# MLP down projection rewritten as a one-level Strassen–Winograd product, with a DRAM scratch pool and a new final layer-norm tail

A Trainium2 kernel in Tile, reviewed for correctness before it was run.

## The reference

~~~python
import jax
import jax.numpy as jnp
from jax import lax
import numpy as np
D_MODEL = 1024
BATCH = 1
SEQ = 512
DEPTH = 1
Q_BLOCK = 128
LN_EPS = 1e-5
GLA_HEADS = 4
GLA_DK = 48
GLA_DV = 96
GLA_GATE_RANK = 16
GLA_TAU = 16.0
GLA_CHUNK = 64
DSA_HEADS = 5
DSA_DH = 64
DSA_LATENT = 128
IDX_HEADS = 8
IDX_DIM = 64
DSA_TOPK_MAX = 256
SB_HEADS = 5
SB_DH = 64
GLA_WIDTH = GLA_HEADS * GLA_DV
DSA_WIDTH = DSA_HEADS * DSA_DH
SB_WIDTH = SB_HEADS * SB_DH
MIX_WIDTH = GLA_WIDTH + DSA_WIDTH + SB_WIDTH
MEM_TOKENS = 256
MEM_HEADS = 4
MEM_DH = D_MODEL // MEM_HEADS
D_FF = 4 * D_MODEL
ALPHA = (2.0 * DEPTH) ** 0.25
BETA = (8.0 * DEPTH) ** -0.25
ALIBI_SLOPES = tuple(2.0 ** (-8.0 * (i + 1) / DSA_HEADS) for i in range(DSA_HEADS))
COL_SIZES = (
    GLA_HEADS * GLA_DK,
    GLA_HEADS * GLA_DK,
    GLA_WIDTH,
    GLA_GATE_RANK,
    GLA_WIDTH,
    DSA_WIDTH,
    DSA_DH,
    DSA_LATENT,
    IDX_HEADS * IDX_DIM,
    IDX_DIM,
    IDX_HEADS,
    SB_WIDTH,
    SB_WIDTH,
    SB_WIDTH,
)
P_IN = sum(COL_SIZES)
SPLIT_POINTS = tuple(int(v) for v in np.cumsum(COL_SIZES)[:-1])
kernel_name = 'hybrid_gla_dsa_stickbreaking_deepnorm'
def layer_norm(x, g, b):
    xf = x.astype(jnp.float32)
    mu = jnp.mean(xf, axis=-1, keepdims=True)
    var = jnp.mean(jnp.square(xf - mu), axis=-1, keepdims=True)
    return ((xf - mu) * lax.rsqrt(var + LN_EPS) * g + b).astype(x.dtype)
def gla_mixer(q, k, v, gate_lr, g, gate_w2, gate_b, norm_g):
    B, L = q.shape[0], q.shape[1]
    H, dk, dv, C = GLA_HEADS, GLA_DK, GLA_DV, GLA_CHUNK
    N = L // C
    f32 = jnp.float32
    log_a = jax.nn.log_sigmoid((gate_lr @ gate_w2 + gate_b).astype(f32)) / GLA_TAU
    log_a = log_a.reshape(B, N, C, H, dk)
    qf = q.astype(f32).reshape(B, N, C, H, dk) * (dk ** -0.5)
    kf = k.astype(f32).reshape(B, N, C, H, dk)
    vf = v.astype(f32).reshape(B, N, C, H, dv)
    bcum = jnp.cumsum(log_a, axis=2)
    b_last = bcum[:, :, -1]
    q_t = qf * jnp.exp(bcum)
    k_t = kf * jnp.exp(-bcum)
    k_end = kf * jnp.exp(b_last[:, :, None] - bcum)
    causal = jnp.tril(jnp.ones((C, C), dtype=bool))
    scores = jnp.einsum('bnchd,bnshd->bnhcs', q_t, k_t)
    scores = jnp.where(causal, scores, 0.0)
    o_intra = jnp.einsum('bnhcs,bnshv->bnchv', scores, vf)
    dS = jnp.einsum('bnchd,bnchv->nbhdv', k_end, vf)
    decay = jnp.exp(jnp.moveaxis(b_last, 1, 0))
    def step(S, inp):
        dS_n, dec_n = inp
        return dec_n[..., None] * S + dS_n, S
    S0 = jnp.zeros((B, H, dk, dv), f32)
    _, S_prev = lax.scan(step, S0, (dS, decay))
    o_inter = jnp.einsum('bnchd,nbhdv->bnchv', q_t, S_prev)
    o = (o_intra + o_inter).reshape(B, L, H, dv)
    o = o * lax.rsqrt(jnp.mean(jnp.square(o), axis=-1, keepdims=True) + LN_EPS) * norm_g
    o = o * jax.nn.silu(g.astype(f32))
    return o.reshape(B, L, H * dv).astype(q.dtype)
def dsa_mixer(q, k_sh, v_lat, iq, ik, iw, w_uv):
    B, L = q.shape[0], q.shape[1]
    f32 = jnp.float32
    topk = min(DSA_TOPK_MAX, L // 4)
    nb = L // Q_BLOCK
    key_pos = jnp.arange(L)
    kv = jnp.concatenate([k_sh, v_lat], axis=-1)
    slopes = jnp.asarray(ALIBI_SLOPES, f32)
    idx_scale = (IDX_HEADS ** -0.5) * (IDX_DIM ** -0.5)
    def block(i):
        t0 = i * Q_BLOCK
        qb = lax.dynamic_slice_in_dim(q, t0, Q_BLOCK, axis=1)
        iqb = lax.dynamic_slice_in_dim(iq, t0, Q_BLOCK, axis=1)
        iwb = lax.dynamic_slice_in_dim(iw, t0, Q_BLOCK, axis=1)
        qpos = t0 + jnp.arange(Q_BLOCK)
        causal = key_pos[None, :] <= qpos[:, None]
        rel = jax.nn.relu(jnp.einsum('bthd,bsd->bths', iqb, ik).astype(f32))
        isc = jnp.einsum('bths,bth->bts', rel, iwb.astype(f32)) * idx_scale
        isc = jnp.where(causal[None], isc, -jnp.inf)
        _, idx = lax.top_k(isc, topk)
        valid = idx <= qpos[None, :, None]
        sel = jax.vmap(lambda a, j: a[j])(kv, idx)
        k_sel = sel[..., :DSA_DH]
        v_sel = sel[..., DSA_DH:]
        dist = (qpos[None, :, None] - idx).astype(f32)
        s = jnp.einsum('bthd,btkd->bhtk', qb, k_sel).astype(f32) * (DSA_DH ** -0.5)
        s = s - slopes[None, :, None, None] * dist[:, None]
        s = jnp.where(valid[:, None], s, -jnp.inf)
        p = jax.nn.softmax(s, axis=-1).astype(v_sel.dtype)
        o_lat = jnp.einsum('bhtk,btkc->bthc', p, v_sel)
        o = jnp.einsum('bthc,hcd->bthd', o_lat, w_uv)
        return o.reshape(B, Q_BLOCK, DSA_WIDTH)
    out = lax.map(block, jnp.arange(nb))
    return jnp.moveaxis(out, 0, 1).reshape(B, L, DSA_WIDTH)
def sb_mixer(q, k, v):
    B, L = q.shape[0], q.shape[1]
    f32 = jnp.float32
    nb = L // Q_BLOCK
    key_pos = jnp.arange(L)
    def block(i):
        t0 = i * Q_BLOCK
        qb = lax.dynamic_slice_in_dim(q, t0, Q_BLOCK, axis=1)
        qpos = t0 + jnp.arange(Q_BLOCK)
        strict = key_pos[None, :] < qpos[:, None]
        z = jnp.einsum('bthd,bshd->bhts', qb, k).astype(f32) * (SB_DH ** -0.5)
        log_1mb = jnp.where(strict, jax.nn.log_sigmoid(-z), 0.0)
        rev = lax.cumsum(log_1mb, axis=3, reverse=True)
        suffix = jnp.concatenate([rev[..., 1:], jnp.zeros_like(rev[..., :1])], axis=-1)
        w = jnp.where(strict, jnp.exp(jax.nn.log_sigmoid(z) + suffix), 0.0)
        o = jnp.einsum('bhts,bshd->bthd', w.astype(v.dtype), v)
        return o.reshape(B, Q_BLOCK, SB_WIDTH)
    out = lax.map(block, jnp.arange(nb))
    return jnp.moveaxis(out, 0, 1).reshape(B, L, SB_WIDTH)
def hybrid_mixer(h, w_in, gate_w2, gate_b, gla_norm_g, w_uv, w_out):
    B, L = h.shape[0], h.shape[1]
    proj = h @ w_in
    (gq, gk, gv, glr, gg, dq, dk, dv, iq, ik, iw, sq, sk, sv) = jnp.split(proj, SPLIT_POINTS, axis=-1)
    o_gla = gla_mixer(gq.reshape(B, L, GLA_HEADS, GLA_DK), gk.reshape(B, L, GLA_HEADS, GLA_DK),
                      gv.reshape(B, L, GLA_HEADS, GLA_DV), glr, gg.reshape(B, L, GLA_HEADS, GLA_DV),
                      gate_w2, gate_b, gla_norm_g)
    o_dsa = dsa_mixer(dq.reshape(B, L, DSA_HEADS, DSA_DH), dk, dv,
                      iq.reshape(B, L, IDX_HEADS, IDX_DIM), ik, iw, w_uv)
    o_sb = sb_mixer(sq.reshape(B, L, SB_HEADS, SB_DH), sk.reshape(B, L, SB_HEADS, SB_DH),
                    sv.reshape(B, L, SB_HEADS, SB_DH))
    o = jnp.concatenate([o_gla, o_dsa, o_sb], axis=-1)
    return o @ w_out
def mem_attn(h, mem, w_q, w_kv, w_o):
    B, L = h.shape[0], h.shape[1]
    M = mem.shape[1]
    q = (h @ w_q).reshape(B, L, MEM_HEADS, MEM_DH)
    kv = mem @ w_kv
    k = kv[..., :D_MODEL].reshape(B, M, MEM_HEADS, MEM_DH)
    v = kv[..., D_MODEL:].reshape(B, M, MEM_HEADS, MEM_DH)
    s = jnp.einsum('blhd,bmhd->bhlm', q, k).astype(jnp.float32) * (MEM_DH ** -0.5)
    p = jax.nn.softmax(s, axis=-1).astype(v.dtype)
    o = jnp.einsum('bhlm,bmhd->blhd', p, v).reshape(B, L, D_MODEL)
    return o @ w_o
def sq_relu_mlp(h, w_up, b_up, w_down, b_down):
    u = jax.nn.relu(h @ w_up + b_up)
    return (u * u) @ w_down + b_down
def setup_inputs(seed: int = 0) -> dict:
    key = jax.random.key(seed)
    ks = jax.random.split(key, 26)
    f32 = jnp.float32
    def nrm(k, shape, scale):
        return jax.random.normal(k, shape, f32) * scale
    def gain(k, shape):
        return 1.0 + 0.02 * jax.random.normal(k, shape, f32)
    return {
        'x': nrm(ks[0], (BATCH, SEQ, D_MODEL), 1.0),
        'mem': nrm(ks[1], (BATCH, MEM_TOKENS, D_MODEL), 1.0),
        'ln_in_g': gain(ks[2], (D_MODEL,)),
        'ln_in_b': nrm(ks[3], (D_MODEL,), 0.02),
        'w_in': nrm(ks[4], (DEPTH, D_MODEL, P_IN), D_MODEL ** -0.5),
        'gla_gate_w2': nrm(ks[5], (DEPTH, GLA_GATE_RANK, GLA_HEADS * GLA_DK), GLA_GATE_RANK ** -0.5),
        'gla_gate_b': nrm(ks[6], (DEPTH, GLA_HEADS * GLA_DK), 0.1),
        'gla_norm_g': gain(ks[7], (DEPTH, GLA_DV)),
        'dsa_w_uv': nrm(ks[8], (DEPTH, DSA_HEADS, DSA_LATENT, DSA_DH), DSA_LATENT ** -0.5),
        'w_out': nrm(ks[9], (DEPTH, MIX_WIDTH, D_MODEL), BETA * MIX_WIDTH ** -0.5),
        'ln_mix_g': gain(ks[10], (DEPTH, D_MODEL)),
        'ln_mix_b': nrm(ks[11], (DEPTH, D_MODEL), 0.02),
        'w_mem_q': nrm(ks[12], (DEPTH, D_MODEL, D_MODEL), D_MODEL ** -0.5),
        'w_mem_kv': nrm(ks[13], (DEPTH, D_MODEL, 2 * D_MODEL), D_MODEL ** -0.5),
        'w_mem_o': nrm(ks[14], (DEPTH, D_MODEL, D_MODEL), BETA * D_MODEL ** -0.5),
        'ln_mem_g': gain(ks[15], (DEPTH, D_MODEL)),
        'ln_mem_b': nrm(ks[16], (DEPTH, D_MODEL), 0.02),
        'w_up': nrm(ks[17], (DEPTH, D_MODEL, D_FF), D_MODEL ** -0.5),
        'b_up': nrm(ks[18], (DEPTH, D_FF), 0.02),
        'w_down': nrm(ks[19], (DEPTH, D_FF, D_MODEL), BETA * D_FF ** -0.5),
        'b_down': nrm(ks[20], (DEPTH, D_MODEL), 0.02),
        'ln_ffn_g': gain(ks[21], (DEPTH, D_MODEL)),
        'ln_ffn_b': nrm(ks[22], (DEPTH, D_MODEL), 0.02),
    }
def reference(x, mem, ln_in_g, ln_in_b, w_in, gla_gate_w2, gla_gate_b, gla_norm_g, dsa_w_uv,
              w_out, ln_mix_g, ln_mix_b, w_mem_q, w_mem_kv, w_mem_o, ln_mem_g, ln_mem_b,
              w_up, b_up, w_down, b_down, ln_ffn_g, ln_ffn_b):
    h = layer_norm(x, ln_in_g, ln_in_b)
    for l in range(DEPTH):
        f = hybrid_mixer(h, w_in[l], gla_gate_w2[l], gla_gate_b[l], gla_norm_g[l], dsa_w_uv[l], w_out[l])
        h = layer_norm(ALPHA * h + f, ln_mix_g[l], ln_mix_b[l])
        f = mem_attn(h, mem, w_mem_q[l], w_mem_kv[l], w_mem_o[l])
        h = layer_norm(ALPHA * h + f, ln_mem_g[l], ln_mem_b[l])
        f = sq_relu_mlp(h, w_up[l], b_up[l], w_down[l], b_down[l])
        h = layer_norm(ALPHA * h + f, ln_ffn_g[l], ln_ffn_b[l])
    return h
_drawn_inputs = setup_inputs
def setup_inputs(seed=0):
    import zlib
    import numpy as np
    out = dict(_drawn_inputs(seed))
    spreads = {}
    factors = {'gla_gate_w2': 2.975,
     'gla_gate_b': 6.794,
     'gla_norm_g': 27.625,
     'ln_mix_g': 2.798,
     'ln_mix_b': 2.715,
     'ln_mem_g': 2.742,
     'ln_mem_b': 2.719,
     'b_up': 4.617,
     'b_down': 18.842,
     'ln_ffn_g': 7.531,
     'ln_ffn_b': 7.757}
    for name, (base, spread) in spreads.items():
        noise = np.random.default_rng([zlib.crc32(name.encode()), seed]).standard_normal(out[name].shape)
        drawn = base * np.exp(spread * noise) if base else spread * noise
        out[name] = jnp.asarray(drawn.astype(out[name].dtype))
    for name, factor in factors.items():
        out[name] = (out[name] * factor).astype(out[name].dtype)
    return out
~~~

## The kernel before

This version passed the check below.

Parts that the change does not touch are left out, as marked.

~~~python
from contextlib import ExitStack
import numpy as np
import concourse.bass as bass
import concourse.tile as tile
from concourse import mybir
from concourse._compat import with_exitstack
F32 = mybir.dt.float32
F32R = mybir.dt.float32r
U32 = mybir.dt.uint32
AF = mybir.ActivationFunctionType
OP = mybir.AluOpType
AX = mybir.AxisListType
PSUM = bass.MemoryType.PSUM
T, D = 512, 1024
NT, NK = T // 128, D // 128
EPS = 1e-5
ALPHA = 2.0 ** 0.25
GLA_H, GLA_DK, GLA_DV, TAU = 4, 48, 96, 16.0
DSA_H, IDX_H, SB_H = 5, 8, 5
SLOPES = [2.0 ** (-8.0 * (i + 1) / DSA_H) for i in range(DSA_H)]
IDX_SCALE = (IDX_H ** -0.5) * (64 ** -0.5)
TOPK = 128
MEM, MEM_H = 256, 4
DFF = 4096
C_GQ, C_GK, C_GV, C_GLR, C_GG = 0, 192, 384, 768, 784
C_DQ, C_DK, C_DV, C_IQ, C_IK, C_IW = 1168, 1488, 1552, 1680, 2192, 2256
C_SQ, C_SK, C_SV = 2264, 2584, 2904
MASKED, TAKEN = -1e30, -3e38
class View:
# ... lines 30 to 37 left out
    def to_broadcast(self, shape):
        return self._then(np.broadcast_to(self.ids, shape), "to_broadcast", shape)
    def reshape(self, *free):
        shape = self.ids.shape
        names = [f"d{i}" for i in range(max(len(shape) - 1, len(free)))]
# ... lines 43 to 78 left out
class VTile:
    def __init__(self, pool, shape, dtype, name):
        self.pool, self.shape, self.dtype, self.name = pool, shape, dtype, name
        self.width = int(np.prod(shape[1:]))
        self.whole = pool.psum
        self.got = None
        self.accesses = []
        self.ops = []
        self.end = 0.0
    def place(self):
        if self.got is None:
            p = self.pool
            self.got = p.real.tile(self.shape, self.dtype, name=self.name, tag=p.tag or self.name)
        return self.got
class VPool:
    def __init__(self, real, tag, bufs, psum=False):
        self.real, self.tag, self.bufs, self.psum = real, tag, bufs, psum
        self.free = [0.0] * (bufs or 0)
        self.load = None
    def tile(self, shape, dtype, name):
        t = VTile(self, shape, dtype, name)
        n = shape[0] * t.width
        return View(t, np.arange(n).reshape(shape))
class Engine:
    def __init__(self, prog, name):
        self._prog, self._name = prog, name
    def __getattr__(self, method):
        return lambda *a, **k: self._prog.record(self._name, method, a, k)
class Op:
    __slots__ = ("ways", "deps", "tiles", "prio", "rank", "after", "left", "ready", "end", "nbytes", "slack", "took", "ahead", "start")
class Program:
    LAG = {"tensor": {"tensor": 0.0, "vector": 200.0, "scalar": 200.0, "gpsimd": 225.0, "sync": 225.0},
           "vector": {"tensor": 260.0, "vector": 127.0, "scalar": 128.0, "gpsimd": 155.0, "sync": 150.0},
           "scalar": {"tensor": 280.0, "vector": 131.0, "scalar": 150.0, "gpsimd": 180.0, "sync": 150.0},
           "gpsimd": {"tensor": 200.0, "vector": 75.0, "scalar": 85.0, "gpsimd": 110.0, "sync": 100.0}}
    ENGINES = ("tensor", "vector", "scalar", "gpsimd", "sync")
    def __init__(self, nc):
        self.nc = nc
        self.ops = []
        self.clock, self.pace, self.ahead = 0.0, 1.0, 1e9
        for e in self.ENGINES:
            setattr(self, e, Engine(self, e))
    def record(self, engine, method, args, kwargs):
        self.either((engine, method, args, kwargs))
    def either(self, *ways, slack=0.0):
        op = Op()
        op.prio, op.slack, op.nbytes, op.ahead = self.clock, slack, 0, self.ahead
        self.clock += self.pace
        _, method, args, kwargs = ways[0]
        outs = [kwargs["out"] if "out" in kwargs else args[0]]
        if kwargs.get("accum_out") is not None:
            outs.append(kwargs["accum_out"])
        views = [a for a in list(args) + list(kwargs.values()) if isinstance(a, View)]
        writes = [v for v in outs if isinstance(v, View)]
        reads = [v for v in views if not any(v is w for w in writes)]
        if method == "copy_predicated":
            reads.append(writes[0])
        i = len(self.ops)
        op.deps, op.tiles = set(), []
        for v, w in [(v, False) for v in reads] + [(v, True) for v in writes]:
            t = v.root
            rows, cols = v.region()
            for j, jw, jr, jc in t.accesses:
                if j != i and (w or jw) and rows & jr and cols & jc:
                    op.deps.add(j)
            if w:
                t.accesses = [a for a in t.accesses if a[0] == i or (a[2] & ~rows) or (a[3] & ~cols)]
            t.accesses.append((i, w, rows, cols))
            if t not in op.tiles:
                op.tiles.append(t)
                t.ops.append(op)
        op.ways = {}
        for e, m, a, k in ways:
            op.ways[e] = (m, a, k, self.price(op, e, m, a, k, writes, reads), self.shares(e, m, a))
        self.ops.append(op)
    def shares(self, e, m, args):
        if e == "gpsimd":
            return m not in ("memset", "iota", "dma_start")
        if e != "vector":
            return False
        sources = [a for a in args[1:] if isinstance(a, View) and a.ids.size > 16 * a.ids.shape[0]]
        if m in ("tensor_scalar", "tensor_copy"):
            return not any(v.root.whole for v in sources + [args[0]])
        if m in ("tensor_tensor", "scalar_tensor_tensor", "tensor_tensor_scan", "copy_predicated"):
            return sum(not v.root.whole for v in sources) > 1
        return False
    def price(self, op, e, m, args, kwargs, writes, reads):
        views = writes + reads
        some = writes[0] if writes else reads[0]
        n = max(v.ids[0].size for v in (writes + reads if m not in ("matmul", "transpose") else [some]))
        if m == "dma_start":
            n = some.ids.size
            step, run = [v.ap for v in args if not isinstance(v, View)][0][-1] if len(views) == 1 else (1, 512)
            run = 4 * run if step == 1 else 4
            op.nbytes = max(4.0 * n * (1 if run >= 512 else 2), 158.0 * 4 * n / run)
            return 1000.0 if e == "gpsimd" else 60.0
        if e == "tensor":
            if m == "transpose":
                return 109.0
            r = args[1].root.dtype == F32R
            if not r and some.ids.shape[0] <= 64:
                return max(0.9 * n, 107.0)
            return 0.4167 * n + 13 if r and n >= 256 else max(1.675 * n, 213.0)
        psum = any(v.root.whole for v in writes + reads)
        scalars = sum(isinstance(a, View) for a in list(args[2:]) + list(kwargs.values()))
        if e == "vector":
            if m == "reciprocal":
                return 70.0 + 6.25 * n
            fast = m in ("tensor_scalar", "tensor_copy") and not psum
            extra = 60.0 * scalars if m == "tensor_scalar" else 60.0 * (m == "scalar_tensor_tensor")
            return 70.0 + extra + n * (0.52 if fast else 1.042)
        if e == "scalar":
            return (55.0 if psum else 95.0) + 0.833 * n + 93.0 * scalars
        if m == "tensor_tensor":
            return 300.0 + 165.0 * n if kwargs["op"] == OP.pow else 115.0 + 2.17 * n
        return (36.0 if m == "memset" else 150.0) + 0.835 * n
    def issue(self, look):
        ops = self.ops
        for op in ops:
            op.after, op.left, op.ready = [], len(op.deps), 0.0
        for i, op in enumerate(ops):
            for j in op.deps:
                ops[j].after.append(i)
        line = sorted(range(len(ops)), key=lambda i: ops[i].prio)
        for r, i in enumerate(line):
            ops[i].rank = r
        tiles = {t for op in ops for t in op.tiles if t.pool.bufs}
        for t in tiles:
            t.first, t.last = min(o.rank for o in t.ops), max(o.rank for o in t.ops)
            t.users = len(t.ops)
            if t.pool.load is None:
                t.pool.load = np.zeros(len(ops) + 1, int)
            t.pool.load[t.first:t.last + 1] += 1
        for p in {t.pool for t in tiles}:
            if p.load.max() > p.bufs:
                r = int(p.load.argmax())
                raise RuntimeError(f"{p.tag}: {p.load.max()} in use: {sorted(t.name for t in tiles if t.pool is p and t.first <= r <= t.last)}")
        waiting = {e: [] for e in self.ENGINES}
        for i, op in enumerate(ops):
            if not op.left:
                for e in op.ways:
                    waiting[e].append(i)
        free = {e: 0.0 for e in waiting}
        port = 0.0
        dma = 0.0
        holding, done = set(), [False] * len(ops)
        front = 0
        order = []
        def slots(op, at):
            new = {}
            for t in op.tiles:
                if t.pool.bufs and t not in holding:
                    new.setdefault(t.pool, []).append(t)
            for p, ts in new.items():
                if len(p.free) < len(ts):
                    return None
                for t in ts:
                    if t.first > front and p.load[front:t.first].max() + len(ts) > p.bufs:
                        return None
                at = max(at, sorted(p.free)[len(ts) - 1])
            return at
        while len(order) < len(ops):
            while done[line[front]]:
                front += 1
            now = ops[line[front]].prio
            best = None
            for e, ids in waiting.items():
                pick = None
                for i in ids:
                    op = ops[i]
                    if op.prio > now + min(look, op.ahead):
                        continue
                    begin = slots(op, op.ready)
                    if begin is None:
                        continue
                    starts = {w: max(begin, free[w], port if op.ways[w][4] else 0.0) for w in op.ways}
                    if len(op.ways) > 1:
                        ends = [(starts[w] + op.ways[w][3] + op.slack * (n == 0), w)
                                for n, w in enumerate(op.ways)]
                        if min(ends)[1] != e:
                            continue
                    at = starts[e]
                    key = (at, op.prio)
                    if pick is None or key < pick[0]:
                        pick = (key, i)
                if pick is not None and (best is None or pick[0] < best[0]):
                    best = (pick[0], pick[1], e)
            if best is None:
                raise RuntimeError(f"no place: front {front}, {len(ops) - len(order)} left")
            (at, _), i, e = best
            op = ops[i]
            for w in op.ways:
                waiting[w].remove(i)
            done[i] = True
            for t in op.tiles:
                if t.pool.bufs and t not in holding:
                    holding.add(t)
                    t.pool.free.remove(max(x for x in t.pool.free if x <= at))
                    if t.first > front:
                        t.pool.load[front:t.first] += 1
            op.start = at
            free[e] = op.end = at + op.ways[e][3]
# ... lines 281 to 286 left out
            for j in op.after:
                to = next(iter(ops[j].ways))
                ops[j].ready = max(ops[j].ready, op.end + (0.0 if op.nbytes else self.LAG[e][to]))
                ops[j].left -= 1
                if not ops[j].left:
                    for w in ops[j].ways:
                        waiting[w].append(j)
            for t in op.tiles:
                if t.pool.bufs:
                    t.users -= 1
                    t.end = max(t.end, op.end + 200.0)
                    if not t.users:
                        t.pool.free.append(t.end)
            order.append(i)
        real = lambda a: a.real() if isinstance(a, View) else a
        for i in order:
            method, args, kwargs, *_ = ops[i].ways[ops[i].took]
            f = getattr(getattr(self.nc, ops[i].took), method)
            f(*[real(a) for a in args], **{k: real(a) for k, a in kwargs.items()})
        return max(op.end for op in ops)
def f32(ap):
    return ap.bitcast(F32)
@with_exitstack
def trunk_kernel(ctx: ExitStack, tc: tile.TileContext, x, mem, ln_in_g, ln_in_b, w_in, gate_w2,
                 gate_b, norm_g, w_uv, w_out, ln_mix_g, ln_mix_b, w_mem_q, w_mem_kv, w_mem_o,
                 ln_mem_g, ln_mem_b, w_up, b_up, w_down, b_down, ln_ffn_g, ln_ffn_b, out):
    real = tc.nc
    x, mem, out = x[0], mem[0], out[0]
    w_in, gate_w2, w_uv, w_out = w_in[0], gate_w2[0], w_uv[0], w_out[0]
    w_mem_q, w_mem_kv, w_mem_o, w_up, w_down = (w[0] for w in (w_mem_q, w_mem_kv, w_mem_o, w_up, w_down))
    real.scalar.preload_act_table_set("natural_log_exp_and_others")
    def pool(name, tag, bufs, space=None):
        kw = {"space": space} if space else {}
        got = ctx.enter_context(tc.tile_pool(name=name, bufs=bufs or 1, **kw))
        return VPool(got, tag, bufs, space is not None)
    cst = pool("cst", None, 0)
    small = pool("small", "sm", 24)
    wr_pool = pool("wr", "wr", 4)
    wh_pool = pool("wh", "wh", 5)
    wl_pool = pool("wl", "wl", 5)
    half = pool("half", "t2", 8)
    pages = pool("pages", "pg", 31)
    psum = pool("psum", "ps", 8, PSUM)
    nc = Program(real)
    slack = [0.0]
    def page(shape, dtype, name):
        return pages.tile([128] + shape, dtype, name)
    def temp(name, n=512, dtype=F32):
        return half.tile([128, n], dtype, name)
    def tiny(n, name):
        return small.tile([128, n], F32, name)
    def bank(name, shape=(512,)):
        return psum.tile([128] + list(shape), F32, name)
    def pool_tt(o, a, b, op):
        nc.gpsimd.tensor_tensor(o, a, b, op=op)
    def any_tt(o, a, b, op):
        nc.either(("vector", "tensor_tensor", (o, a, b), dict(op=op)),
                  ("gpsimd", "tensor_tensor", (o, a, b), dict(op=op)))
    def mm(o, a, b, start, stop):
        nc.tensor.matmul(o, a, b, start=start, stop=stop, skip_group_check=True)
    def mm3(o, ah, al, bh, bl, start, stop):
        mm(o, ah, bh, start, False)
        mm(o, ah, bl, False, False)
        mm(o, al, bh, False, stop)
    def split(hi, lo, src, slack=0.0):
        nc.either(("scalar", "copy", (hi, src), {}),
                  ("gpsimd", "tensor_scalar", (hi, src, 1.0, 0.0), dict(op0=OP.mult, op1=OP.add)),
                  ("vector", "tensor_scalar", (hi, src, 1.0, 0.0), dict(op0=OP.mult, op1=OP.add)))
        nc.either(("vector", "tensor_tensor", (lo, src, f32(hi)), dict(op=OP.subtract)),
                  ("gpsimd", "tensor_tensor", (lo, src, f32(hi)), dict(op=OP.subtract)), slack=slack)
    def split_ps(hi, lo, ps, scale=1.0):
        nc.scalar.activation(hi, ps, AF.Copy, scale=scale)
        if scale == 1.0:
            nc.vector.tensor_tensor(lo, ps, f32(hi), op=OP.subtract)
        else:
            nc.vector.scalar_tensor_tensor(lo, ps, scale, f32(hi), op0=OP.mult, op1=OP.subtract)
    mhalf = cst.tile([128, 16], F32, "mhalf")
    nc.gpsimd.memset(mhalf, -0.5)
    ident = cst.tile([128, 128], F32, "ident")
# ... lines 366 to 368 left out
    scan_mask = cst.tile([128, 512], F32, "scan_mask")
    nc.gpsimd.memset(scan_mask, 1.0)
    nc.gpsimd.memset(scan_mask[:, 0:512:64], 0.0)
    ps = bank("ps_warm")
    for _ in range(WARM_UP):
        mm(ps, ident, scan_mask, True, True)
    def col_const(name, src, n):
        t = cst.tile([128, n], F32, name)
        nc.sync.dma_start(t, src.rearrange("(k p) -> p k", p=128))
        return t
    def split_weights(raw, hi, lo):
        split(hi, lo, raw, slack[0])
    def load_cols(w, cols, name, later=0.0):
        raw = wr_pool.tile([128, NK, 128], F32, "r_" + name)
        wv = w.rearrange("(k p) c -> p k c", p=128)
        for c, n, at in cols:
            nc.sync.dma_start(raw[:, :, at:at + n], wv[:, :, c:c + n])
        hi = wh_pool.tile([128, NK, 128], F32R, "h_" + name)
        lo = wl_pool.tile([128, NK, 128], F32R, "l_" + name)
        end = cols[-1][1] + cols[-1][2]
        nc.clock += later
        if end == 128:
            split_weights(raw, hi, lo)
        else:
            split_weights(raw[:, :, :end], hi[:, :, :end], lo[:, :, :end])
        nc.clock -= later
        return hi, lo
    def load_rows(w, r0, name, n=1, c0=0, width=1024):
        raw = wr_pool.tile([128, n, width], F32, "r_" + name)
        nc.sync.dma_start(raw, w[r0:r0 + 128 * n, c0:c0 + width].rearrange("(k p) c -> p k c", p=128))
        hi = wh_pool.tile([128, n, width], F32R, "h_" + name)
        lo = wl_pool.tile([128, n, width], F32R, "l_" + name)
        split_weights(raw, hi, lo)
        return hi, lo
    first = None
    x_pg = []
    for t in range(NT):
        p = page([D], F32, f"x{t}")
        for c in range(2):
            cc = slice(512 * c, 512 * c + 512)
            nc.sync.dma_start(p[:, cc], x[128 * t:128 * t + 128, cc])
        x_pg.append(p)
        if t == 1:
            gb_cols = {"in": (col_const("g_in", ln_in_g, NK), col_const("b_in", ln_in_b, NK))}
            first = load_cols(w_in, [(C_IK, 64, 0), (C_GLR, 16, 64)], "ik_glr", FIRST_LATER)
            second = load_cols(w_in, [(C_IQ, 128, 0)], "iq", SECOND_LATER)
    def mean_scale(st, name):
        mv = tiny(2, "mv_" + name)
        nc.vector.bn_aggr(mv, st)
        ve = tiny(1, "ve_" + name)
        nc.vector.tensor_scalar(ve, mv[:, 1:2], EPS, None, op0=OP.add)
        rs = tiny(1, "rs_" + name)
        nc.gpsimd.tensor_tensor(rs, ve, mhalf[:, 0:1], op=OP.pow)
        return mv, rs
    def center(y, mv, rs):
        nc.vector.tensor_scalar(y, y, mv[:, 0:1], rs, op0=OP.subtract, op1=OP.mult)
    def ln_hat(y, name):
        st = small.tile([128, 2, 6], F32, "st_" + name)
        for c in range(2):
            nc.vector.bn_stats(st[:, c, :], y[:, 512 * c:512 * c + 512])
        mv, rs = mean_scale(st, name)
        center(y, mv, rs)
    def ln_transposed(hat, g, b, hT, t0, n):
        w = 128 * n
        for k0 in range(0, NK, 512 // w):
            kk = 512 // w
            ps = bank("ps_lt", (kk, w))
            for k in range(kk):
                for t in range(n):
                    nc.tensor.transpose(ps[:, k, 128 * t:128 * t + 128],
                                        hat[t0 + t][:, 128 * (k0 + k):128 * (k0 + k) + 128], ident)
            for k in range(kk):
                kt = k0 + k
                cols = slice(128 * t0, 128 * t0 + w)
                h32 = temp("h32")[:, :w]
                gs, bs = g[:, kt:kt + 1], b[:, kt:kt + 1]
                nc.either(("scalar", "activation", (h32, ps[:, k, :], AF.Identity), dict(bias=bs, scale=gs)),
                          ("vector", "tensor_scalar", (h32, ps[:, k, :], gs, bs), dict(op0=OP.mult, op1=OP.add)))
                split(hT[kt][:, 0, cols], hT[kt][:, 1, cols], h32)
    def gb_rows(g, b, scale, name):
        res = []
        for nm, v in (("g", g), ("b", b)):
            p = page([D], F32, f"{nm}bc_{name}")
            nc.scalar.dma_start(p, v.to_broadcast([128, D]))
            if scale != 1.0:
                nc.gpsimd.tensor_scalar(p, p, scale, 0.0, op0=OP.mult, op1=OP.add)
            res.append(p)
        return res
    def new_hT(name):
# ... lines 458 to 463 left out
    rel = cst.tile([128, 512], F32, "rel")
    nc.gpsimd.iota(rel, pattern=[[1, 512]], base=-384, channel_multiplier=-1, allow_small_or_imprecise_dtypes=True)
    cmask_f = cst.tile([128, 128], F32, "cmask_f")
# ... lines 467 to 470 left out
    cmask = cst.tile([128, 128], U32, "cmask")
    nc.vector.tensor_copy(cmask, cmask_f)
    tri_f = cst.tile([128, 128], F32, "tri_f")
# ... lines 474 to 476 left out
    negtri = cst.tile([128, 128], F32R, "negtri")
    nc.vector.tensor_copy(negtri, tri_f)
    ones_f = cst.tile([128, 128], F32, "ones_f")
    nc.gpsimd.memset(ones_f, -1.0)
    negones = cst.tile([128, 128], F32R, "negones")
    nc.vector.tensor_copy(negones, ones_f)
    w2p = cst.tile([16, 2, 2, 64], F32, "w2p")
    nc.gpsimd.memset(w2p, 0.0)
    nc.scalar.dma_start(w2p[:, :, :, 0:GLA_DK], gate_w2.rearrange("r (p e d) -> r p e d", p=2, e=2))
    gbp = cst.tile([128, 2], F32, "gbp")
    nc.gpsimd.memset(gbp, 0.0)
    for e in range(2):
        nc.scalar.dma_start(gbp[64 * e:64 * e + GLA_DK, :],
                            gate_b[0].rearrange("(p e d) -> e d p", p=2, e=2)[e])
    def gemm_T(src, wh, wl, ps, split, m=128):
        for t0, t1 in (((0, 256), (256, 512)) if split else ((0, 512),)):
            for k in range(NK):
                mm3(ps[:m, t0:t1], wh[:, k, :m], wl[:, k, :m], src[k][:, 0, t0:t1], src[k][:, 1, t0:t1],
                    k == 0 and t0 == 0, k == NK - 1)
    def proj_T(cols, name, m=128, split=False, weights=None):
        ahead, nc.ahead = nc.ahead, 1e9
        wh, wl = weights or load_cols(w_in, cols, name)
# ... lines 499 to 502 left out
    def proj_tok(cols, name):
# ... lines 504 to 506 left out
        for k0 in range(0, NK, 2):
            raw = wr_pool.tile([128, 2, n], F32, "r_" + name)
# ... lines 509 to 512 left out
            hi = wh_pool.tile([128, 2, n], F32R, "h_" + name)
            lo = wl_pool.tile([128, 2, n], F32R, "l_" + name)
# ... lines 515 to 521 left out
        return banks
    def stack(dst, ps, r, scale):
        nc.scalar.activation(dst[0:64], ps[r:r + 64], AF.Copy, scale=scale)
        nc.vector.scalar_tensor_tensor(dst[64:128], ps[r:r + 64], scale, f32(dst[0:64]),
# ... lines 526 to 544 left out
    iw = cst.tile([128, NT, IDX_H], F32, "iw")
# ... lines 546 to 569 left out
    E = [E_pg[0][:, 0:128], E_pg[0][:, 128:384], E_pg[0][:, 384:768], E_pg[1][:, 0:512]]
# ... lines 571 to 609 left out
    dec = cst.tile([128, 2, 8], F32, "dec")
# ... lines 611 to 635 left out
    ng = cst.tile([128, 3], F32, "ng")
# ... lines 637 to 667 left out
    S = lambda c, p: s_pg[(c // 2) % 2][:, c % 2, p, :]
    for b in range(NT):
        tt = slice(128 * b, 128 * b + 128)
        A = a_pg[:, b % 2]
# ... lines 672 to 889 left out
    def dsa(pair, heads, mk):
# ... lines 891 to 893 left out
        if len(heads) == 2:
            work = [(64 * e, n, i, e, n == 0 and i == 0) for n, j in enumerate(js) for i in range(j + 1) for e in range(2)]
        else:
            work = [(64 * n, n, i, 0, i == 0) for i in range(js[1] + 1) for n, j in enumerate(js) if i <= j]
        for row, n, i, e, first in work:
            mm(po[row:row + 64, n, :], dv[i][:, 64 * heads[e]:64 * heads[e] + 64], pT[e][n][:, i, :],
               first, i == js[n])
        to = [mix[mk][:, i, 256 * pair:256 * pair + 256].reshape(2, 128) for i in range(2)]
        if len(heads) == 2:
            split_ps(to[0], to[1], po[:, 0:2, :])
        else:
            for n in range(2):
                split_ps(to[0][0:64, n, :], to[1][0:64, n, :], po[64 * n:64 * n + 64, n, :])
    for pair in range(2):
        for heads, mk in (((0, 1), 3), ((2, 3), 4), ((4,), 5)):
            dsa(pair, heads, mk)
            some_kv()
    for _ in kv:
        pass
    def gemm_tok(lhs, w, k0, nk, name, done, tail=4, ends=None):
        banks = [[bank(f"ps_{name}{c}") for c in range(2)] for _ in range(NT)]
        def part(o, k, t, c0, n, wh, wl, first, last):
            tt = slice(128 * t, 128 * t + 128)
            cc = slice(c0, c0 + n)
            mm3(o, lhs[k][:, 0, tt], lhs[k][:, 1, tt], wh[:, 0, cc], wl[:, 0, cc], first, last)
        for k in range(nk - tail):
            wh, wl = load_rows(w, 128 * (k0 + k), name)
            for t in range(NT):
                for c in range(2):
                    part(banks[t][c], k, t, 512 * c, 512, wh, wl, k == 0, False)
        wts = [load_rows(w, 128 * (k0 + k), name) for k in range(nk - tail, nk)]
        for t in range(NT):
            parts = [(0, 512, banks[t][0]), (512, 512, banks[t][1])]
            if ends is not None and t == NT - 1:
                nc.vector.tensor_tensor(ends[:, 512:], banks[t][1], ends[:, 512:], op=OP.add)
                parts[1:] = [(c0, 256, bank(f"ps_{name}e")[:, 0:256]) for c0 in (512, 768)]
            for c0, n, o in parts:
                for i, (wh, wl) in enumerate(wts):
                    part(o, nk - tail + i, t, c0, n, wh, wl, n == 256 and i == 0, i == tail - 1)
            done(t, [(slice(c0, c0 + n), o) for c0, n, o in parts])
    def residual(res, t, parts, name):
        n = 512 if len(parts) == 2 else 256
        st = small.tile([128, D // n, 6], F32, "st_" + name)
        for cc, o in parts:
            nc.vector.tensor_tensor(res[t][:, cc], o, res[t][:, cc], op=OP.add)
            for c0 in range(cc.start, cc.stop, n):
                nc.vector.bn_stats(st[:, c0 // n, :], res[t][:, c0:c0 + n])
        return mean_scale(st, name)
    def normed(res, t, parts, name):
        mv, rs = residual(res, t, parts, name)
        center(res[t], mv, rs)
    def gain_shift(hat, gb, t, later=0.0):
        nc.clock += later
        any_tt(hat[t], hat[t], gb[0], OP.mult)
        any_tt(hat[t], hat[t], gb[1], OP.add)
        nc.clock -= later
    gb = gb_rows(ln_in_g[None, :], ln_in_b[None, :], ALPHA, "in")
    res = []
    for t in range(NT):
        p = page([D], F32, f"res{t}")
        nc.scalar.dma_start(p, x[128 * t:128 * t + 128, :])
        ln_hat(p, "again")
        res.append(p)
        gain_shift(res, gb, t)
    h1T = new_hT("h1T")
    def after_mix(t, parts):
        normed(res, t, parts, "mix")
        if t % 2:
            ln_transposed(res, *gb_cols["mix"], h1T, t - 1, 2)
    gemm_tok(mix, w_out, 0, NK, "wo", after_mix)
    gb = gb_rows(ln_mix_g, ln_mix_b, ALPHA, "mix")
    for t in range(NT):
        gain_shift(res, gb, t, GAIN_LATER)
    oT = [None] * NK
    for h in range(MEM_H):
        qT = []
        for d in range(2):
            dt = 2 * h + d
            wh, wl = load_cols(w_mem_q, [(128 * dt, 128, 0)], "wmq")
            ps = bank("ps_q")
            gemm_T(h1T, wh, wl, ps, dt < 4)
            q = page([2, T], F32R, "qT")
            split_ps(q[:, 0, :], q[:, 1, :], ps, 256.0 ** -0.5)
            qT.append(q)
        pT = [page([2, T], F32R, f"mpT{i}") for i in range(2)]
        for t in range(NT):
            tt = slice(128 * t, 128 * t + 128)
            ps = bank("ps_ms")
            for d in range(2):
                dt = 2 * h + d
                kh, kl = (kms[dt // 4][i][:, dt % 4, :] for i in range(2))
                mm3(ps[:, :MEM], qT[d][:, 0, tt], qT[d][:, 1, tt], kh, kl, d == 0, d == 1)
            st = tiny(2, "mst")
            nc.vector.tensor_reduce(out=st[:, 0:1], in_=ps[:, :MEM], axis=AX.X, op=OP.max, negate=True)
            p = temp("mp")
            nc.scalar.activation(p[:, :MEM], ps[:, :MEM], AF.Exp, bias=st[:, 0:1], accum_out=st[:, 1:2])
            nc.vector.reciprocal(st[:, 1:2], st[:, 1:2])
            nc.vector.tensor_scalar(p[:, :MEM], p[:, :MEM], st[:, 1:2], None, op0=OP.mult)
            pt = bank("ps_mpt", (2, 128))
            for m in range(2):
                nc.tensor.transpose(pt[:, m, :], p[:, 128 * m:128 * m + 128], ident)
            split_ps(pT[0][:, :, tt], pT[1][:, :, tt], pt)
        for d in range(2):
            dt = 2 * h + d
            ps = bank("ps_mo")
            for m in range(2):
                dd = slice(128 * dt, 128 * dt + 128)
                mm3(ps, vm[m][0][:, dd], vm[m][1][:, dd], pT[0][:, m, :], pT[1][:, m, :], m == 0, m == 1)
            oT[dt] = page([2, T], F32R, f"oT{dt}")
            split_ps(oT[dt][:, 0, :], oT[dt][:, 1, :], ps)
    h2T = new_hT("h2T")
    def after_mem(t, parts):
        normed(res, t, parts, "mem")
        if t % 2:
            ln_transposed(res, *gb_cols["mem"], h2T, t - 1, 2)
    gemm_tok(oT, w_mem_o, 0, NK, "wmo", after_mem)
    gb = gb_rows(ln_mem_g, ln_mem_b, ALPHA, "mem")
    bd = page([D], F32, "bd")
    nc.scalar.dma_start(bd, b_down.to_broadcast([128, D]))
    pool_tt(gb[1], gb[1], bd, OP.add)
    for t in range(NT):
        gain_shift(res, gb, t, GAIN_LATER)
    NF = DFF // 128 // 2
    slack[0] = M_SLACK
    def up(f, split):
        wh, wl = load_cols(w_up, [(128 * f, 128, 0)], "up")
        ps = bank("ps_up")
        gemm_T(h2T, wh, wl, ps, split)
        r = temp("ur")
        nc.scalar.activation(r, ps, AF.Relu, bias=bup[:, f:f + 1])
        u = page([2, T], F32R, "u2")
        nc.vector.tensor_tensor(r, r, r, op=OP.mult)
        nc.scalar.copy(u[:, 0, :], r)
        nc.vector.tensor_tensor(u[:, 1, :], r, f32(u[:, 0, :]), op=OP.subtract)
        return u
    us = [up(f, f < 4) for f in range(NF)]
    for c in range(2):
        banks = [bank("ps_dn") for _ in range(NT)]
        cc = slice(512 * c, 512 * c + 512)
        for f in range(0, NF, 2):
            wh, wl = load_rows(w_down, 128 * f, "dn", 2, 512 * c, 512)
            for k in range(2):
                for t in range(NT):
                    tt = slice(128 * t, 128 * t + 128)
                    u = us[f + k]
                    mm3(banks[t], u[:, 0, tt], u[:, 1, tt], wh[:, k, :], wl[:, k, :], f + k == 0, f + k == NF - 1)
        for t in range(NT):
            nc.vector.tensor_tensor(res[t][:, cc], banks[t], res[t][:, cc], op=OP.add)
    us = [up(NF + f, False) for f in range(NF)]
    gbf = gb_rows(ln_ffn_g, ln_ffn_b, 1.0, "ffn")
    def after_ffn(t, parts):
        y = res[t]
        mv, rs = residual(res, t, parts, "ffn")
        if t < NT - 1:
            nc.vector.scalar_tensor_tensor(y, y, mv[:, 0:1], gbf[0], op0=OP.subtract, op1=OP.mult)
            nc.scalar.activation(y, y, AF.Copy, scale=rs)
            pool_tt(y, y, gbf[1], OP.add)
            nc.sync.dma_start(out[128 * t:128 * t + 128, :], y)
            return
        for cc in (slice(0, 512), slice(512, D)):
            nc.vector.scalar_tensor_tensor(y[:, cc], y[:, cc], mv[:, 0:1], gbf[0][:, cc], op0=OP.subtract, op1=OP.mult)
        for cc in (slice(0, 512), slice(512, D)):
            nc.vector.scalar_tensor_tensor(y[:, cc], y[:, cc], rs, gbf[1][:, cc], op0=OP.mult, op1=OP.add)
            nc.sync.dma_start(out[128 * t:128 * t + 128, cc], y[:, cc])
    gemm_tok(us, w_down, NF, NF, "dn2", after_ffn, ends=res[NT - 1])
    with tc.manual_schedule():
        nc.issue(LOOK)
WARM_UP = 3
SECOND_LATER = 200.0
FIRST_LATER = 60.0
TOPK_STRETCH = 10.0
GQK_PACE = 1.0
GATE_PACE = 3.0
GATE_AHEAD = 80.0
LOOK = 560.0
KV_STEPS = (0, 0, 0, 1, 3, 3, 2, 4, 1, 1)
GAIN_LATER = 400.0
W_SLACK = 300.0
M_SLACK = 600.0
_INS = ["x", "mem", "ln_in_g", "ln_in_b", "w_in", "gla_gate_w2", "gla_gate_b", "gla_norm_g", "dsa_w_uv",
        "w_out", "ln_mix_g", "ln_mix_b", "w_mem_q", "w_mem_kv", "w_mem_o", "ln_mem_g", "ln_mem_b",
        "w_up", "b_up", "w_down", "b_down", "ln_ffn_g", "ln_ffn_b"]
def kernel(**inputs):
    import numpy as np
    import concourse.bacc as bacc
    from concourse.bass_utils import run_bass_kernel_spmd
    nc = bacc.Bacc("TRN2", target_bir_lowering=False, num_devices=1)
    arrays, args = {}, []
    for name in _INS:
        a = np.ascontiguousarray(inputs[name])
        arrays[f"in_{name}_dram"] = a
        args.append(nc.dram_tensor(f"in_{name}_dram", a.shape, mybir.dt.from_np(a.dtype), kind="ExternalInput").ap())
    args.append(nc.dram_tensor("out_0_dram", (1, T, D), F32, kind="ExternalOutput").ap())
    with tile.TileContext(nc) as tc:
        trunk_kernel(tc, *args)
    r = run_bass_kernel_spmd(nc, [arrays], core_ids=[0])
    return r.results[0]["out_0_dram"]
~~~

## The change

The down projection `u @ w_down` is recast as seven block products in place of eight, pairing adjacent 128-row feature blocks, token halves and column halves. P1, P6 and P4 accumulate while the up projection runs. P7, P5, P3 and P2 follow from the kept activation sums, from weight sums parked in DRAM and from reloaded weight rows. The last four feature pairs are preloaded, so that each row block of the output can be normalised and stored as soon as its own products are complete.

~~~diff
--- before.py
+++ after.py
@@ -198,8 +198,9 @@
             op.after, op.left, op.ready = [], len(op.deps), 0.0
         for i, op in enumerate(ops):
             for j in op.deps:
                 ops[j].after.append(i)
+        self.order = order = []
         line = sorted(range(len(ops)), key=lambda i: ops[i].prio)
         for r, i in enumerate(line):
             ops[i].rank = r
         tiles = {t for op in ops for t in op.tiles if t.pool.bufs}
@@ -222,9 +223,8 @@
         port = 0.0
         dma = 0.0
         holding, done = set(), [False] * len(ops)
         front = 0
-        order = []
         def slots(op, at):
             new = {}
             for t in op.tiles:
                 if t.pool.bufs and t not in holding:
@@ -317,17 +317,18 @@
     real.scalar.preload_act_table_set("natural_log_exp_and_others")
     def pool(name, tag, bufs, space=None):
         kw = {"space": space} if space else {}
         got = ctx.enter_context(tc.tile_pool(name=name, bufs=bufs or 1, **kw))
-        return VPool(got, tag, bufs, space is not None)
+        return VPool(got, tag, bufs, space is PSUM)
     cst = pool("cst", None, 0)
     small = pool("small", "sm", 24)
     wr_pool = pool("wr", "wr", 4)
     wh_pool = pool("wh", "wh", 5)
     wl_pool = pool("wl", "wl", 5)
     half = pool("half", "t2", 8)
     pages = pool("pages", "pg", 31)
     psum = pool("psum", "ps", 8, PSUM)
+    dram = pool("dram", None, 0, bass.MemoryType.DRAM)
     nc = Program(real)
     slack = [0.0]
     def page(shape, dtype, name):
         return pages.tile([128] + shape, dtype, name)
@@ -1012,51 +1013,147 @@
     nc.scalar.dma_start(bd, b_down.to_broadcast([128, D]))
     pool_tt(gb[1], gb[1], bd, OP.add)
     for t in range(NT):
         gain_shift(res, gb, t, GAIN_LATER)
-    NF = DFF // 128 // 2
+    NP = DFF // 256
     slack[0] = M_SLACK
-    def up(f, split):
+    def up(f, split, to):
         wh, wl = load_cols(w_up, [(128 * f, 128, 0)], "up")
         ps = bank("ps_up")
         gemm_T(h2T, wh, wl, ps, split)
         r = temp("ur")
-        nc.scalar.activation(r, ps, AF.Relu, bias=bup[:, f:f + 1])
-        u = page([2, T], F32R, "u2")
-        nc.vector.tensor_tensor(r, r, r, op=OP.mult)
-        nc.scalar.copy(u[:, 0, :], r)
-        nc.vector.tensor_tensor(u[:, 1, :], r, f32(u[:, 0, :]), op=OP.subtract)
-        return u
-    us = [up(f, f < 4) for f in range(NF)]
-    for c in range(2):
-        banks = [bank("ps_dn") for _ in range(NT)]
-        cc = slice(512 * c, 512 * c + 512)
-        for f in range(0, NF, 2):
-            wh, wl = load_rows(w_down, 128 * f, "dn", 2, 512 * c, 512)
-            for k in range(2):
-                for t in range(NT):
-                    tt = slice(128 * t, 128 * t + 128)
-                    u = us[f + k]
-                    mm3(banks[t], u[:, 0, tt], u[:, 1, tt], wh[:, k, :], wl[:, k, :], f + k == 0, f + k == NF - 1)
-        for t in range(NT):
-            nc.vector.tensor_tensor(res[t][:, cc], banks[t], res[t][:, cc], op=OP.add)
-    us = [up(NF + f, False) for f in range(NF)]
+        b = bup[:, f:f + 1]
+        nc.scalar.activation(r, ps, AF.Relu, bias=b)
+        nc.either(("vector", "scalar_tensor_tensor", (to, ps, b, r), dict(op0=OP.add, op1=OP.mult)),
+                  ("scalar", "activation", (to, r, AF.Square), {}))
+    def two_parts(hi, lo, src):
+        nc.scalar.copy(hi, src)
+        any_tt(lo, src, f32(hi), OP.subtract)
+    def raw_down(i, k):
+        r = wr_pool.tile([128, 1024], F32, f"r_dn{k}")
+        nc.sync.dma_start(r, w_down[256 * i + 128 * k:256 * i + 128 * k + 128, :])
+        return r
+    sums = []
+    L, R = slice(0, 512), slice(512, 1024)
+    def products(banks, todo, p, start, stop):
+        tt = slice(128 * p, 128 * p + 128)
+        for name, (ah, al), (bh, bl) in todo:
+            mm3(banks[name, p], ah[:, tt], al[:, tt], bh, bl, start, stop)
+    def first_weights(i):
+        r0, r1 = raw_down(i, 0), raw_down(i, 1)
+        t3 = temp("t3")
+        any_tt(t3, r1[:, R], r0[:, R], OP.subtract)
+        any_tt(r0[:, R], r0[:, R], r0[:, L], OP.subtract)
+        kept = dram.tile([128, 1024], F32, f"t13_{i}")
+        nc.sync.dma_start(kept[:, L], r0[:, R])
+        nc.sync.dma_start(kept[:, R], t3)
+        sums.append(kept)
+        any_tt(r1[:, R], r1[:, R], r0[:, R], OP.subtract)
+        any_tt(r1[:, L], r1[:, R], r1[:, L], OP.subtract)
+        hi = [wh_pool.tile([128, n], F32R, f"h_dn{n}") for n in (512, 1024)]
+        lo = [wl_pool.tile([128, n], F32R, f"l_dn{n}") for n in (512, 1024)]
+        split_weights(r0[:, L], hi[0], lo[0])
+        split_weights(r1, hi[1], lo[1])
+        return [(hi[0], lo[0]), (hi[1][:, R], lo[1][:, R]), (hi[1][:, L], lo[1][:, L])]
+    banks = {}
+    keep = []
+    def first_products(i):
+        pg = keep[i]
+        block = lambda n: pg[:, n, :]
+        ends = page([2, 2, 256], F32R, "ends")
+        two_parts(ends[:, 0], ends[:, 1], pg[:, 0:4:3, :])
+        any_tt(block(0), block(0), block(1), OP.subtract)
+        any_tt(block(1), block(1), block(3), OP.add)
+        s2 = temp("s2", 256)
+        any_tt(s2, block(3), block(0), OP.subtract)
+        mid = temp("mid", 512, F32R).reshape(2, 256)
+        two_parts(mid[:, 0], mid[:, 1], s2)
+        any_tt(block(3), block(2), s2, OP.subtract)
+        b11, t2, t4 = first_weights(i)
+        if i == 0:
+            for name in ("1", "6", "4"):
+                for p in range(2):
+                    banks[name, p] = bank(f"ps_dn{name}")
+        for p in range(2):
+            products(banks, [("1", (ends[:, 0, 0, :], ends[:, 1, 0, :]), b11), ("6", (mid[:, 0], mid[:, 1]), t2),
+                             ("4", (ends[:, 0, 1, :], ends[:, 1, 1, :]), t4)], p, i == 0, i == NP - 1)
+    def add(t, cc, o, op=OP.add):
+        nc.vector.tensor_tensor(res[t][:, cc], res[t][:, cc], o, op=op)
+    for i in range(NP):
+        pg = page([4, 256], F32, "keep")
+        keep.append(pg)
+        for e in range(2):
+            up(2 * i + e, i < 2, pg.reshape(1024)[:, 512 * e:512 * e + 512])
+        if i:
+            first_products(i - 1)
+    first_products(NP - 1)
+    later = []
+    for p in range(2):
+        six = temp("six")
+        nc.scalar.copy(six, banks["6", p])
+        add(p + 2, L, banks["4", p], OP.subtract)
+        add(p, L, banks["1", p])
+        nc.vector.tensor_tensor(six, banks["1", p], six, op=OP.add)
+        later.append(six)
+    nc.clock += DOWN_LATER
+    for p in range(2):
+        for t, cc in ((p, R), (p + 2, L), (p + 2, R)):
+            any_tt(res[t][:, cc], res[t][:, cc], later[p], OP.add)
+    nc.clock -= DOWN_LATER
     gbf = gb_rows(ln_ffn_g, ln_ffn_b, 1.0, "ffn")
-    def after_ffn(t, parts):
+    def second_parts(i, tail):
+        a = [page([4, 256], F32R, f"a{n}") for n in range(2)]
+        two_parts(a[0], a[1], keep[i])
+        r0 = wr_pool.tile([128, 1024], F32, "r_t13")
+        nc.sync.dma_start(r0, sums[i])
+        r1 = raw_down(i, 1)
+        right = []
+        for r in (r0, r1):
+            if tail:
+                hi, lo = (page([1024], F32R, f"b{n}") for n in range(2))
+            else:
+                hi, lo = wh_pool.tile([128, 1024], F32R, "h_dn"), wl_pool.tile([128, 1024], F32R, "l_dn")
+            two_parts(hi, lo, r)
+            right += [(hi[:, L], lo[:, L]), (hi[:, R], lo[:, R])]
+        left = [(a[0][:, n, :], a[1][:, n, :]) for n in range(4)]
+        return [("7", left[0], right[1]), ("5", left[1], right[0]), ("3", left[3], right[3]), ("2", left[2], right[2])]
+    for i in range(NP - TAIL):
+        todo = second_parts(i, False)
+        if i == 0:
+            for name, *_ in todo:
+                for p in range(2):
+                    banks[name, p] = bank(f"ps_dn{name}")
+        for one in todo:
+            for p in range(2):
+                products(banks, [one], p, i == 0, False)
+    rest = [second_parts(i, True) for i in range(NP - TAIL, NP)]
+    def after_ffn(t):
         y = res[t]
-        mv, rs = residual(res, t, parts, "ffn")
-        if t < NT - 1:
-            nc.vector.scalar_tensor_tensor(y, y, mv[:, 0:1], gbf[0], op0=OP.subtract, op1=OP.mult)
-            nc.scalar.activation(y, y, AF.Copy, scale=rs)
-            pool_tt(y, y, gbf[1], OP.add)
-            nc.sync.dma_start(out[128 * t:128 * t + 128, :], y)
-            return
-        for cc in (slice(0, 512), slice(512, D)):
+        st = small.tile([128, 2, 6], F32, "st_ffn")
+        for c, cc in ((1, R), (0, L)):
+            nc.vector.bn_stats(st[:, c, :], y[:, cc])
+        mv, rs = mean_scale(st, "ffn")
+        for cc in (L, R):
             nc.vector.scalar_tensor_tensor(y[:, cc], y[:, cc], mv[:, 0:1], gbf[0][:, cc], op0=OP.subtract, op1=OP.mult)
-        for cc in (slice(0, 512), slice(512, D)):
+        for cc in (L, R):
             nc.vector.scalar_tensor_tensor(y[:, cc], y[:, cc], rs, gbf[1][:, cc], op0=OP.mult, op1=OP.add)
             nc.sync.dma_start(out[128 * t:128 * t + 128, cc], y[:, cc])
-    gemm_tok(us, w_down, NF, NF, "dn2", after_ffn, ends=res[NT - 1])
+    for p in range(2):
+        for n, name in enumerate(("7", "5", "3", "2")):
+            for i, todo in enumerate(rest):
+                products(banks, [todo[n]], p, False, i == TAIL - 1)
+            if name == "7":
+                add(p + 2, L, banks[name, p])
+                add(p + 2, R, banks[name, p])
+            elif name == "5":
+                add(p + 2, R, banks[name, p])
+                add(p, R, banks[name, p])
+                after_ffn(p + 2)
+            elif name == "3":
+                add(p, R, banks[name, p])
+            else:
+                add(p, L, banks[name, p])
+                after_ffn(p)
     with tc.manual_schedule():
         nc.issue(LOOK)
 WARM_UP = 3
 SECOND_LATER = 200.0
@@ -1069,8 +1166,10 @@
 KV_STEPS = (0, 0, 0, 1, 3, 3, 2, 4, 1, 1)
 GAIN_LATER = 400.0
 W_SLACK = 300.0
 M_SLACK = 600.0
+DOWN_LATER = 60.0
+TAIL = 4
 _INS = ["x", "mem", "ln_in_g", "ln_in_b", "w_in", "gla_gate_w2", "gla_gate_b", "gla_norm_g", "dsa_w_uv",
         "w_out", "ln_mix_g", "ln_mix_b", "w_mem_q", "w_mem_kv", "w_mem_o", "ln_mem_g", "ln_mem_b",
         "w_up", "b_up", "w_down", "b_down", "ln_ffn_g", "ln_ffn_b"]
 def kernel(**inputs):
~~~

## The check

The check is the build for the chip, then a run in the instruction-level simulator with its race detector on. The run must end, and the outputs must be finite and agree with the reference within bounds. The ways it can end:

A. it passes
B. a data race: two accesses to the same memory (SBUF, PSUM or DRAM) that nothing orders, a PSUM bank conflict among them
C. a semaphore race: a wait that different increments can meet, or an increment or clear that is not ordered with a wait and can change what the wait sees
D. deadlock or hang: instructions wait on each other for ever, whether the build finds the cycle, the simulator stops, or the run times out
E. NaN or inf turns up in an output or on the way
F. wrong values: finite, but they differ from the reference by more than the check allows
G. a read of memory that was never written or still holds another tile's data, or an access out of bounds
H. the build refuses the kernel: no space, an operand or instruction that the hardware rules do not allow, or a check of the builder such as low-precision accumulation
I. the chip stops the program with an error

## The review, before the run

**Algebra.** `pg` holds A11, A21, A12, A22 as blocks 0 to 3, because `up(2 * i + e, ...)` writes 512 tokens of one feature block at a time.
- `first_products` leaves block 0 = A11−A21 (S3), block 1 = A21+A22 (S1), block 2 = A12 and block 3 = A12−S2 (S4), with s2 = A22−S3 = S2. A11 and A22 are split into `ends` before they are overwritten.
- `first_weights` makes T3 = B22−B12 and T1 = B12−B11, then T2 = B22−T1 and T4 = T2−B21, in an order that never reads a lost value.
- P1, P6 and P4 use (A11, B11), (S2, T2) and (A22, T4). The second phase uses (S3, T3), (S1, T1), (S4, B22) and (A12, B21), matching `right` = [T1, T3, B21, B22].
- The recombination gives C11 = P1+P2, C12 = P1+P6+P5+P3, C21 = P1+P6+P7−P4 and C22 = P1+P6+P7+P5. Each `add` was matched to its term, including `OP.subtract` for P4.
- `after_ffn(p + 2)` follows "5" and `after_ffn(p)` follows "2". Both rows are complete by then.

**PSUM.** Phase one holds six accumulators plus one `ps_up`, which is 7 of 8. All readers of "1", "6" and "4" are recorded before `nc.clock += DOWN_LATER`, so they rank ahead of the eight phase-two banks. That makes exactly 8 of 8.
- Every accumulator owns a whole bank. `start` is set only on the first matmul at i == 0, so no other group's bits are cleared (the Trainium skill's PSUM page). Tail matmuls pass `start=False`.
- Order within a bank follows from `whole` tracking. `space is PSUM` stays true for the PSUM pool and becomes false for DRAM.
- The new `scalar_tensor_tensor` reads one PSUM tensor, `ps`, with `r` in SBUF. That respects the one-PSUM-input limit for VectorE on the same page. It also waits for the Relu through `r`, so the two readers of the bank do not overlap.

**Pages (31).** Phase one peaks at 16 `keep` + 8 `h2T` + 4 `res` = 28. The early `gb` and `bd` pages are gone before `keep` grows large. The tail needs 4 × (2 + 4) = 24, plus 4 `res`, plus 2 `gbf`, which is 30. When `a` of i = 15 is written the count is 18 + 2 + 1 + 6 = 27. This is the tightest pool, and it fits.

**Other pools.** `wr` needs 2 of 4 in rank order, and `wh` and `wl` need 2 of 5. `half` holds `ur`, `s2`, `mid`, `t3` or two `six` tiles, out of 8. No new tile exceeds its tag's existing width.

**DRAM scratch.** Each `t13_{i}` has its own tag, and none is reused. Both halves are written before `nc.sync.dma_start(r0, sums[i])`. `sums[i]` is a tracked View, so the load is emitted after both stores and is a tracked read of a tile. Sharing the sync queue would not order them (the skill's DMA page), so the tile's completion waits must do it, and they cover pool tiles. `t3` and `r0` are released only after the stores that read them.

**Scheduling.** Emission stays one topological order. The `+60` adds into `res` precede the next recorded `res` use by about 384 operations in the loop alone. The `+400` gain and shift precede it by more than 1000. No front operation waits on something outside `LOOK`. `order` is moved, and also kept as `self.order`.

**In-place operations.** `block(n)` and `res[t][:, cc]` build a new View per call, so reads are recorded. `six` is passed as one object, but its write still depends on the earlier copy.

**Numerics.** Block sums raise operand sizes by about 1.4 to 2. Products have a standard deviation near 11 against a down-projection result near 5.5, so cancellation costs a small factor on roughly fp32 accuracy. This code lies after the top-k choice, so no selection can flip.

**Least trusted place.** The view forms are the weakest point: `pg[:, 0:4:3, :]`, whose step does not divide its span, and `pg.reshape(1024)`, which merges dimensions through code left out here. `max(len(shape) - 1, len(free))` suggests that both directions are handled. The DRAM tile passed whole to a DMA comes next.

Chances: A 88%, B 2%, C 0.5%, D 1%, E 0.5%, F 2.5%, G 1%, H 4%, I 0.5%.

Forecast: A.

## The result

The version passed the check. It also gave the right result on a Trainium2 chip.

## Which parts matter

Each of these was run through the same check:

- the change without its part at lines 321 to 321 (from `return VPool(got, tag, bufs, space is not None)`) of the kernel before: passed the check

## Why

**The algebra.** The seven products are the usual Winograd set, and the in-place updates keep the operands alive long enough.
- `any_tt(t3, r1[:, R], r0[:, R], OP.subtract)` reads B12 before `any_tt(r0[:, R], r0[:, R], r0[:, L], OP.subtract)` overwrites it. Swapped, `t3` would be B22 − T1, which is T2, and P7 would be wrong but finite (not run).
- `two_parts(ends[:, 0], ends[:, 1], pg[:, 0:4:3, :])` copies A11 and A22 before `block(0)` and `block(3)` change. Recorded dependencies hold the later writes behind these reads.
- `block(2)` is never rewritten, so P2 still finds A12 in the second phase.

**Accumulation across loops.** Each phase-two bank sums twelve pairs in the `NP - TAIL` loop and four more in the tail. The tail's `enumerate(rest)` starts its `i` at 0 again, so reusing `i == 0` as the start flag would have thrown away the first twelve pairs. The line passes a constant: `products(banks, [todo[n]], p, False, i == TAIL - 1)`. Each accumulator has a bank to itself, so one accumulator's start flag cannot clear the bits of another.

**PSUM slots.** Phase one uses six accumulators and one `ps_up`, so 7 of 8. Phase two uses exactly 8. This works because the reads of banks "1", "6" and "4" are recorded before `nc.clock += DOWN_LATER`; only the SBUF adds from `later[p]` move back. If the reads had moved as well, at a pace of 1.0 they would rank 60 ticks later. The two `gb_rows` loads, eight preparation operations and the first matmuls of all eight new banks fit in about 32 ticks. The rank-order load would then reach 14, and `issue` would raise its "in use" error (not run).

**Pages.** In rank order phase one peaks at 28 and the tail at 24 + 4 + 2 = 30, of 31. The `ends` page does not raise the 28: earlier calls find at most fifteen `keep` pages, and by the time `first_products(NP - 2)` is recorded, the last `up` has been recorded and `h2T` is finished with. One more page per tail pair would make 34 and be refused (not run).

**DRAM scratch.** Each `t13_{i}` is a separate tile. Two stores write its halves, and `nc.sync.dma_start(r0, sums[i])` reads both. The Views give the emission order, and Tile's waits on the pool tile give completion. The race detector found nothing.

**The run with a part left out.** With `return VPool(got, tag, bufs, space is not None)` kept, the version still passed. The DRAM tiles are then marked `whole`. In the printed code that flag changes prices and port sharing only for compute operations, and DMAs return from `price` earlier. Any coarser overlap tracking can only add order. The edit is therefore not needed for correctness.

**Not settled.** No run isolates the numeric margin, the page count, `DOWN_LATER` or the View forms. The body of `region` is not printed, so the exact effect of `whole` on dependencies is inferred.

## On a chip

A simulator pass leaves open whether the chip's own timing of DMA completion and PSUM access, and its rounding of the float32r products, agree with the model. The reported run on a Trainium2 chip gave the right result, so no such difference spoiled that run. The error margin there is not given, and this rests on the result and the code.

## The review in hindsight

The forecast was right. The deciding steps were the term-by-term match of the seven products against the in-place updates, and the count of 7 then 8 PSUM banks, which tied the slot reuse to the position of `nc.clock += DOWN_LATER`.

One remark was wrong: of the pages, "This is the tightest pool, and it fits". By the review's own counts the pages reach 30 of 31 while PSUM reaches 8 of 8, so PSUM has no slack at all. The conclusion was not affected.

The review listed `space is PSUM` among its PSUM points without asking whether the edit mattered. The old line is also true for the PSUM pool, and the run with it shows that the check passes without the edit. The figures on cancellation were estimates that no run confirms.

## What to carry to other kernels

When a product is recast with in-place operand sums, write down what each buffer holds after every line and match every term of the recombination. When one accumulation spans two loops, check the start flag in the second loop, because its index may begin at zero again. When a new phase fills every PSUM bank, check that all readers of the old banks come before its first writes in the schedule.
